# A change to a kernel

A Trainium2 kernel in Tile for eight cores. Each change is traced through the code before it is run; then its result is given, and at the end why.

## The inputs

From the reference program:

~~~python
D_MODEL = 2048
BATCH = 1
SEQ = 256
DEPTH = 1
HEAD_DIM = 64
N_Q_HEADS = 16
N_KV_HEADS = 4
Q_PER_KV = N_Q_HEADS // N_KV_HEADS
ATTN_WIDTH = N_Q_HEADS * HEAD_DIM
KV_WIDTH = N_KV_HEADS * HEAD_DIM
WINDOW = 128
BLOCK = 128
NUM_BUCKETS = 32
MAX_EXACT = NUM_BUCKETS // 2
MAX_DISTANCE = 128
CONV_CHANNELS = D_MODEL // 2
CONV_WIDTH = 31
D_FF = ((8 * D_MODEL + 3 * 256 - 1) // (3 * 256)) * 256
EPS = 1e-6
IN_SIZES = [ATTN_WIDTH, KV_WIDTH, KV_WIDTH, CONV_CHANNELS, CONV_CHANNELS, D_MODEL, D_MODEL]
IN_WIDTH = sum(IN_SIZES)
IN_SPLITS = [int(s) for s in np.cumsum(IN_SIZES)[:-1]]
N_MOD = 6
kernel_name = "hybrid_swa_sink_conformer_conv_gated_block"
_drawn_inputs = setup_float32
def setup_float32(seed: int = 0) -> dict:
    key = jax.random.key(0)
    ks = jax.random.split(key, 24)
    nrm = lambda k, shape, s: jax.random.normal(k, shape, jnp.float32) * s
    d = D_MODEL
    return {
        "x": nrm(ks[0], (BATCH, SEQ, d), 1.0),
        "c": nrm(ks[1], (BATCH, d), 1.0),
        "w_ada": nrm(ks[2], (DEPTH, d, N_MOD * d), 0.5 * d ** -0.5),
        "b_ada": nrm(ks[3], (DEPTH, N_MOD * d), 0.02),
        "norm_mix_g": 1.0 + nrm(ks[4], (DEPTH, d), 0.02),
        "w_in": nrm(ks[5], (DEPTH, d, IN_WIDTH), d ** -0.5),
        "q_norm_g": 1.0 + nrm(ks[6], (DEPTH, HEAD_DIM), 0.02),
        "k_norm_g": 1.0 + nrm(ks[7], (DEPTH, HEAD_DIM), 0.02),
        "attn_sinks": nrm(ks[8], (DEPTH, N_Q_HEADS), 0.5),
        "rel_bias": nrm(ks[9], (NUM_BUCKETS, N_Q_HEADS), 0.5),
        "w_attn_out": nrm(ks[10], (DEPTH, ATTN_WIDTH, d), ATTN_WIDTH ** -0.5),
        "conv_w": nrm(ks[11], (DEPTH, CONV_WIDTH, CONV_CHANNELS), CONV_WIDTH ** -0.5),
        "conv_b": nrm(ks[12], (DEPTH, CONV_CHANNELS), 0.02),
        "conv_ln_g": 1.0 + nrm(ks[13], (DEPTH, CONV_CHANNELS), 0.02),
        "conv_ln_b": nrm(ks[14], (DEPTH, CONV_CHANNELS), 0.02),
        "w_conv_out": nrm(ks[15], (DEPTH, CONV_CHANNELS, d), CONV_CHANNELS ** -0.5),
        "w_mix_out": nrm(ks[16], (DEPTH, d, d), d ** -0.5),
        "norm_ffn_g": 1.0 + nrm(ks[17], (DEPTH, d), 0.02),
        "w_ffn_in": nrm(ks[18], (DEPTH, d, 2 * D_FF), d ** -0.5),
        "w_ffn_out": nrm(ks[19], (DEPTH, D_FF, d), D_FF ** -0.5),
    }
def setup_float32(seed=0):
    import zlib
    import numpy as np
    out = dict(_drawn_inputs(seed))
    spreads = {}
    factors = {'b_ada': 2.994,
     'norm_mix_g': 8.0,
     'q_norm_g': 8.0,
     'k_norm_g': 8.0,
     'attn_sinks': 139.947,
     'rel_bias': 3.959,
     'conv_b': 8.0,
     'conv_ln_g': 29.52,
     'conv_ln_b': 30.882,
     'norm_ffn_g': 8.0}
    for name, (base, spread) in spreads.items():
        noise = np.random.default_rng([zlib.crc32(name.encode()), seed]).standard_normal(out[name].shape)
        drawn = base * np.exp(spread * noise) if base else spread * noise
        out[name] = __import__('jax').numpy.asarray(drawn.astype(out[name].dtype))
    for name, factor in factors.items():
        out[name] = (out[name] * factor).astype(out[name].dtype)
    return out
def setup_inputs():
    return {k: jnp.asarray(v).astype(jnp.bfloat16) for k, v in setup_float32(0).items()}
~~~

## The kernel

This version passes the check below.

~~~python
import math
import numpy as np
import ml_dtypes
import concourse.bass as bass
import concourse.tile as tile
from concourse import mybir
from concourse.kernels.custom_comms.operand import get_peer_info
from concourse.libnrt import PhysicalAddress
from concourse.replica_groups import get_cc_xor_peer_info, logical_to_physical_core_id
F32 = mybir.dt.float32
BF = mybir.dt.bfloat16
ACT = mybir.ActivationFunctionType
ALU = mybir.AluOpType
AX = mybir.AxisListType
ET = mybir.EngineType
D = 2048
NCORE = 8
FF = 5632
FS = FF // NCORE
EPS = 1e-6
ALL8 = ("core_a", "core_b", "hbm")
OWN = ("hbm", "core_a", "core_b")
NEG = -1e30
def input_shard_spec():
    last2 = (None, ALL8)
    own2, own3 = (None, OWN), (None, None, OWN)
    return {
        "x": (None, None, "hbm"),
        "norm_mix_g": own2,
        "norm_ffn_g": own2,
        "attn_sinks": last2,
        "rel_bias": last2,
        "conv_w": (None, None, ALL8),
        "conv_b": last2,
        "conv_ln_g": last2,
        "conv_ln_b": last2,
        "w_attn_out": own3,
        "w_conv_out": own3,
        "w_mix_out": own3,
        "w_ffn_out": own3,
    }
def block_of(r):
    return (r & 1) * 4 + (r >> 1)
def _buckets():
    n = np.arange(128)
    nf = np.maximum(n, 1).astype(np.float32)
    large = 16 + (np.log(nf / np.float32(16)) / np.float32(math.log(128 / 16)) * np.float32(16)).astype(np.int32)
    large = np.minimum(large, 31)
    return np.where(n < 16, n, large)
def _constants():
    ident = np.eye(128, dtype=np.float32)
    anti = ident[::-1]
    hot = np.zeros((128, 384), np.float32)
    bk = _buckets()
    for j in range(384):
        dist = 255 - j
        if 0 <= dist < 128:
            hot[bk[dist], j] = 1.0
        else:
            hot[32, j] = NEG
    return np.concatenate([ident, anti, hot], axis=1).astype(ml_dtypes.bfloat16)
def kernel(tc, ins, outs):
    nc = tc.nc
    out = outs[0]
    pe, dve, act, pool, sp = nc.tensor, nc.vector, nc.scalar, nc.gpsimd, nc.sync
    groups = [list(range(NCORE))]
    cbf = _constants()
    cbf_d = nc.inline_tensor(cbf, name="cbf")
    fscr = nc.dram_tensor("fscr", [2, 384], BF)
    with (
        tc.sbuf_pool(name="wp", bufs=1) as wp,
        tc.sbuf_pool(name="ap", bufs=1) as ap,
        tc.sbuf_pool(name="tp", bufs=2) as tp,
        tc.psum_pool(name="pp", bufs=6) as pp,
        tc.psum_pool(name="ps", bufs=2) as ps,
        tc.manual_schedule(engines={ET.PE, ET.Activation, ET.DVE, ET.SP, ET.Pool}),
    ):
        inflight = []
        depth = [4]
        def sp_after(ins_, prev, why):
            tc.add_manual_dep(
                ins_.ins, prev.ins.name,
                mybir.DependencyInfo(mybir.DependencyClass.Sync, mybir.DependencyReason.DATA),
                reason=why,
            )
        def stream(dst, src, after=None):
            ins_ = sp.dma_start(out=dst, in_=src)
            if after is not None:
                sp_after(ins_, after, "exchange first")
            if len(inflight) >= depth[0]:
                sp_after(ins_, inflight[-depth[0]], "stream depth")
            inflight.append(ins_)
        def kview(src, rows0, rows):
            return src[rows0:rows0 + rows, :].rearrange("(k p) c -> p k c", p=128)
        ada_off = {1: 0, 0: 8192, 2: 61440, 4: 69632, 3: 77824, 5: 69632}
        P1 = ap.tile([16, 128], BF, name="P1")
        PB = ap.tile([16, 128], BF, name="PB")
        P2 = ap.tile([34, 128], BF, name="P2")
        P3 = ap.tile([2, 128], BF, name="P3")
        xf = wp.tile([128, 2, 1024], BF, name="xf", offset=77824)
        xnT = wp.tile([128, 8, 256], BF, name="xnT", offset=61440)
        xsrc = ins["x"][0].rearrange("(t p) c -> t p c", p=128)
        act.dma_start(out=xf[:, 0, :], in_=xsrc[0])
        act.dma_start(out=xf[:, 1, :], in_=xsrc[1])
        act.dma_start(out=P1[0:16, :], in_=ins["c"].rearrange("o (k p) -> (o k) p", p=128))
        cb = ap.tile([128, 256], BF, name="cb")
        hotb = ap.tile([33, 384], BF, name="hotb")
        act.dma_start(out=cb[:, 0:128], in_=cbf_d[:, 0:128])
        pid = sp.partition_id()
        par = pid % 2
        own = par * 4 + pid // 2
        apar = act.partition_id() % 2
        vpar = dve.partition_id() % 2
        ppid = pool.partition_id()
        onesf = ap.tile([128, 128], F32, name="onesf")
        dve.memset(onesf[:], 1.0)
        mhalf = ap.tile([128, 8], F32, name="mhalf")
        dve.memset(mhalf[:], -0.5)
        rinvb = ap.tile([128, 257], F32, name="rinvb")
        dve.memset(rinvb[:], 1.0)
        zeros = ap.tile([128, 257], BF, name="zeros")
        dve.memset(zeros[:], 0.0)
        upad = ap.tile([128, 286], BF, name="upad")
        dve.memset(upad[:], 0.0)
        warm = ap.tile([128, 1], F32, name="warm")
        act.activation(warm[:], onesf[:, 0:1], ACT.Square)
        tg = ap.tile([128, 2, 512], F32, name="tg")
        st = ap.tile([128, 2, 2], F32, name="st")
        rb = ap.tile([33, 2], BF, name="rb")
        dve.memset(rb[32:33, :], 1.0)
        snk = ap.tile([128, 2], BF, name="snk")
        def late_params():
            pool.dma_start(out=hotb[:], in_=cbf_d[0:33, 256:640])
            pool.dma_start(out=cb[:, 128:256], in_=cbf_d[:, 128:256])
            pool.dma_start(out=rb[0:32, :], in_=ins["rel_bias"][:, :], allow_slow_non_contiguous=True)
            pool.dma_start(out=snk[:], in_=ins["attn_sinks"][0:1, :].to_broadcast([128, 2]))
        cf = ap.tile([128, 128], F32, name="cf")
        xs = ap.tile([128, 2, 256], BF, name="xs")
        wada = {s: wp.tile([128, 16, 256], BF, name=f"wada{s}", offset=ada_off[s]) for s in (1, 0)}
        ada_src = ins["w_ada"][0]
        def load_ada(s, k4s=range(4), after=None):
            for k4 in k4s:
                stream(wada[s][:, 4 * k4:4 * k4 + 4, :],
                       kview(ada_src[:, bass.ds(own * 256 + s * D, 256)], 512 * k4, 512), after=after)
                after = None
        wcab = wp.tile([128, 8, 2, 256], BF, name="wcab", offset=16384)
        wqkv = wp.tile([128, 8, 384], BF, name="wqkv", offset=24576)
        diag = wp.tile([128, 31, 128], BF, name="diag", offset=32768)
        wg = [wp.tile([128, 16, 256], BF, name=f"wg{i}", offset=45056 + 8192 * i) for i in range(2)]
        wco = wp.tile([128, 8, 256], BF, name="wco", offset=86016)
        wao = wp.tile([128, 8, 256], BF, name="wao", offset=90112)
        wmix = wp.tile([128, 16, 256], BF, name="wmix", offset=94208)
        win = ins["w_in"][0]
        load_ada(1)
        sp.dma_start(
            out=PB[0:12, :],
            in_=ins["b_ada"].rearrange("o (s d) -> (o s) d", s=6)[:, bass.ds(own * 256, 256)].rearrange("s (h p) -> s h p", p=128),
        )
        load_ada(0)
        pair = pid // 2
        def half_rows(h, r0, rows, col, ncol):
            base = par * 1024 if h == 0 else 1024 - par * 1024
            return win[bass.ds(base + r0, rows), :][:, bass.ds(col, ncol)].rearrange("(k p) c -> p k c", p=128)
        for k4 in range(2):
            for j, c0 in enumerate((1536, 2560)):
                stream(wcab[:, 4 * k4:4 * k4 + 4, j, :], half_rows(0, 512 * k4, 512, pair * 256 + c0, 256))
        for k4 in range(2):
            stream(wqkv[:, 4 * k4:4 * k4 + 4, 0:256], half_rows(0, 512 * k4, 512, pair * 256, 256))
        for j, c0 in enumerate((1024, 1280)):
            stream(wqkv[:, :, 256 + 64 * j:320 + 64 * j], half_rows(0, 0, 1024, pair * 64 + c0, 64))
        for i, c0 in enumerate((3584, 5632)):
            for k4 in range(4):
                stream(wg[i][:, 4 * k4:4 * k4 + 4, :], half_rows(k4 // 2, 512 * (k4 % 2), 512, own * 256 + c0, 256))
        def stream_mid():
            for s in (2, 4, 3):
                wada[s] = wp.tile([128, 16, 256], BF, name=f"wada{s}", offset=ada_off[s])
            for w, nm in ((wco, "w_conv_out"), (wao, "w_attn_out")):
                for k4 in range(2):
                    stream(w[:, 4 * k4:4 * k4 + 4, :], kview(ins[nm][0], 512 * k4, 512))
            load_ada(2)
            for k4 in range(4):
                stream(wmix[:, 4 * k4:4 * k4 + 4, :], kview(ins["w_mix_out"][0], 512 * k4, 512))
            load_ada(4)
            load_ada(3, (0, 1))
        def ffn_chunks(wfi_t, c0, cn):
            wfi = ins["w_ffn_in"][0]
            for k2 in range(8):
                for i in range(2):
                    yield (wfi_t[:, 2 * k2:2 * k2 + 2, i, c0:c0 + cn],
                           kview(wfi[:, bass.ds(pid * FS + (i * FF + c0), cn)], 256 * block_of(k2), 256))
        def feed(chunks, n, after=None):
            for _ in range(n):
                stream(*next(chunks), after=after)
                after = None
        def stream_ffn_out():
            wfo = wp.tile([128, 6, 8, 256], BF, name="wfo", offset=45056)
            wfo_src = ins["w_ffn_out"][0].rearrange("(r f) c -> f r c", r=8)
            def rows(j):
                for r4 in range(2):
                    stream(wfo[:, j, 4 * r4:4 * r4 + 4, :], wfo_src[128 * j:128 * j + 128, 4 * r4:4 * r4 + 4, :])
            for j in (0, 1, 2):
                rows(j)
            stream(wfo[0:64, 5, :, :], wfo_src[640:704, :, :])
            wada[5] = wp.tile([128, 16, 256], BF, name="wada5", offset=ada_off[5])
            load_ada(5)
            rows(3)
            rows(4)
            return wfo
        ab = ap.tile([128, 4], F32, name="ab")
        abp = ap.tile([128, 4, 4], F32, name="abp")
        ssum = ap.tile([128, 2], F32, name="ssum")
        srecv = ap.tile([128, 2], F32, name="srecv")
        crecv = ap.tile([128, 512], F32, name="crecv")
        qrecv = ap.tile([128, 2, 256], F32, name="qrecv")
        aball = ap.tile([128, 8, 4], F32, name="aball")
        h16 = [ap.tile([128, 8, 256], BF, name=f"h16{i}") for i in range(2)]
        sall = ap.tile([128, 8, 4], F32, name="sall")
        usend = ap.tile([128, 256], BF, name="usend")
        uall = ap.tile([128, 8, 256], BF, name="uall")
        asend = ap.tile([128, 256], BF, name="asend")
        aall = ap.tile([128, 8, 256], BF, name="aall")
        msend = [ap.tile([128, 2, 128], BF, name=f"msend{h}") for h in range(2)]
        mallb = ap.tile([128, 2, 8, 256], BF, name="mallb")
        mall = [mallb[:, t] for t in range(2)]
        x1send = [ap.tile([128, 2, 129 - t], BF, name=f"x1send{t}") for t in range(2)]
        x1all = [ap.tile([128, 8, 258 - 2 * t], BF, name=f"x1all{t}") for t in range(2)]
        r1col = ap.tile([128, 2], F32, name="r1col")
        r1all = ap.tile([128, 8, 2], F32, name="r1all")
        sqx = ap.tile([128, 2, 256], BF, name="sqx")
        onesb = ap.tile([128, 1], BF, name="onesb")
        gsend = [ap.tile([128, 384 if j == 3 else 256], BF, name=f"gsend{j}") for j in range(5)]
        g35 = mallb[:].rearrange("p t r f -> p (t r f)")[:, 0:3072].rearrange("p (r f) -> p r f", r=8)
        gall = [h16[0][:], h16[1][:], uall[:], g35, aall[:]]
        osend = [ap.tile([128, 256], BF, name=f"osend{t}") for t in range(2)]
        oall = [x1all[t][:].rearrange("p r f -> p (r f)")[:, 0:2048].rearrange("p (r f) -> p r f", r=8) for t in range(2)]
        identb = cb[:, 0:128]
        antib = cb[:, 128:256]
        identf = cf[:, :]
        dve.memset(onesb[:], 1.0)
        def rsqrt_pool(dst, src, n, nm):
            pool.tensor_tensor(dst, src, mhalf[:, 0:n], op=ALU.pow)
        shared = [aball[:], srecv[:], crecv[:], qrecv[:], h16[0][:], h16[1][:], sall[:], uall[:], aall[:], mallb[:], x1all[0][:], x1all[1][:],
                  r1all[:]]
        with tc.collective(replica_groups=groups, shared_outs=shared, sems=20) as cc:
            nsem = [0]
            def gather(o, i, pat):
                s = cc.sems[nsem[0]]
                nsem[0] += 1
                inc = cc.remote_dma_broadcast_einops(o, i, remote_sem=s, repeat=pat)
                cc.wait_inc(s, inc, acquire=[o])
            def swap(o, i):
                s = cc.sems[nsem[0]]
                nsem[0] += 1
                for arm in tc.SwitchCoreId([ET.Pool], n=128):
                    p = get_cc_xor_peer_info(arm.logical, 1)
                    cc.remote_dma(o, i, remote_sem=s, pid=p.peer_pid, routing_id=p.peer_routing_id, dma_engine_mask=p.peer_dma_mask)
                cc.wait_inc(s, 16, acquire=[o])
            def address(arm, r):
                lg = arm.logical - arm.logical % 8 + r
                return PhysicalAddress.from_phys(logical_to_physical_core_id(lg, 0), node_id=arm.pa.node_id)
            def collect(o, i):
                s = cc.sems[nsem[0]]
                nsem[0] += 1
                for arm in tc.SwitchCoreId([ET.Pool], n=128):
                    r = arm.logical % 8
                    root = address(arm, 0)
                    p = get_peer_info(arm.pa, root)
                    cc.remote_dma(o[:, block_of(r), :], i, remote_sem=s, pid=p.peer_pid, routing_id=p.peer_routing_id, dma_engine_mask=p.peer_dma_mask)
                    if r == 0:
                        inc = sum(bin(get_peer_info(address(arm, q), root).peer_dma_mask).count("1") for q in range(8))
                        cc.wait_inc(s, inc, acquire=[o])
            pool.dma_start(out=PB[12:14, :], in_=ins["norm_mix_g"].rearrange("o (k p) -> (o k) p", p=128))
            pool.dma_start(out=PB[14:16, :], in_=ins["norm_ffn_g"].rearrange("o (k p) -> (o k) p", p=128))
            pool.dma_start(out=P2[0:31, :], in_=ins["conv_w"][0])
            pool.dma_start(out=P2[31:32, :], in_=ins["conv_b"][:, :])
            pool.dma_start(out=P2[32:33, :], in_=ins["conv_ln_g"][:, :])
            pool.dma_start(out=P2[33:34, :], in_=ins["conv_ln_b"][:, :])
            ms = ap.tile([128, 2], F32, name="ms")
            rin = ap.tile([128, 2], F32, name="rin")
            PT = ap.tile([128, 68], F32, name="PT")
            th = ap.tile([128, 16], F32, name="th")
            cact = ap.tile([128, 16], BF, name="cact")
            convw = ap.tile([128, 31], F32, name="convw")
            lnh = ap.tile([128, 2], F32, name="lnh")
            def taps(eng, j0, j1):
                for j in range(j0, j1):
                    if eng is act:
                        act.activation(diag[:, j, :], identb, ACT.Copy, scale=convw[:, j:j + 1])
                    else:
                        eng.tensor_scalar(diag[:, j, :], identb, convw[:, j:j + 1], None, op0=ALU.mult)
            def row_stats(t):
                act.activation(tg[:, 0, :], xf[:, t, 0:512], ACT.Square, accum_out=st[:, t, 0:1])
                jd = tp.tile([128, 512], BF, name="junk", bufs=1)
                dve.scalar_tensor_tensor(jd[:], xf[:, t, 512:1024], 1.0, xf[:, t, 512:1024], op0=ALU.mult, op1=ALU.mult,
                                         accum_out=st[:, t, 1:2])
            def normalise(t):
                dve.tensor_scalar(xf[:, t, :], xf[:, t, :], rin[:, t:t + 1], None, op0=ALU.mult)
            def transpose_x(t):
                tq = pp.tile([128, 8, 128], BF, name="tq", tag="acc")
                for k in range(8):
                    pe.transpose(tq[:, k, :], xf[:, t, 128 * k:128 * k + 128], identb)
                dve.tensor_copy(xnT[:, 0:4, 128 * t:128 * t + 128], tq[:, 0:4, :])
                act.copy(xnT[:, 4:8, 128 * t:128 * t + 128], tq[:, 4:8, :])
            def heat(n):
                scratch = pp.tile([128, 256], F32, name="heat", tag="acc")
                for _ in range(n):
                    pe.matmul(scratch[:], zeros[:, 0:128], zeros[:, 0:256], start=True, stop=True)
            heat(16)
            def own_slice(t):
                pool.tensor_copy(xs[:, t, :], xf[:, t, bass.ds((ppid // 2) * 256, 256)])
            row_stats(0)
            row_stats(1)
            dve.tensor_tensor(ssum[:], st[:, :, 0], st[:, :, 1], op=ALU.add)
            swap(srecv[:], ssum[:])
            own_slice(0)
            own_slice(1)
            for i, nm in enumerate(("q_norm_g", "k_norm_g")):
                for h in range(2):
                    pool.dma_start(out=P3[i:i + 1, 64 * h:64 * h + 64], in_=ins[nm][:, :])
            ptp = ps.tile([128, 16], BF, name="ptp", tag="sm")
            pe.transpose(ptp[:], P1[:], identb[0:16, 0:16])
            dve.tensor_copy(PT[:, 0:16], ptp[:])
            heat(13)
            act.activation(th[:], PT[:, 0:16], ACT.Tanh, scale=0.5)
            dve.scalar_tensor_tensor(th[:], th[:], 1.0, PT[:, 0:16], op0=ALU.add, op1=ALU.mult)
            dve.tensor_scalar(cact[:], th[:], 0.5, None, op0=ALU.mult)
            dve.tensor_tensor(ms[:], ssum[:], srecv[:], op=ALU.add)
            dve.tensor_scalar(ms[:], ms[:], 1.0 / D, EPS, op0=ALU.mult, op1=ALU.add)
            rsqrt_pool(rin[:], ms[:], 2, "rin")
            def modulation(s, nm):
                pm = ps.tile([128, 2], F32, name=nm, tag="sm")
                for hf in range(2):
                    for k in range(16):
                        pe.matmul(pm[:, hf:hf + 1], wada[s][:, k, 128 * hf:128 * hf + 128], cact[:, k:k + 1],
                                  start=(k == 0), stop=(k == 15))
                return pm
            mods = ap.tile([128, 6, 2], F32, name="mods")
            def add_bias(s, pm):
                dve.tensor_tensor(mods[:, s, :], pm[:], PT[:, 16 + 2 * s:18 + 2 * s], op=ALU.add)
            def scale_of(dst, s, g0):
                dve.scalar_tensor_tensor(dst, mods[:, s, :], 1.0, PT[:, g0:g0 + 2], op0=ALU.add, op1=ALU.mult)
            pm1 = modulation(1, "pm1")
            ptb = ps.tile([128, 16], BF, name="ptb", tag="sm")
            pe.transpose(ptb[:], PB[:], identb[0:16, 0:16])
            dve.tensor_copy(PT[:, 16:32], ptb[:])
            add_bias(1, pm1)
            scale_of(ab[:, 0:2], 1, 28)
            heat(13)
            for t in range(2):
                normalise(t)
            pm0 = modulation(0, "pm0")
            dve.tensor_tensor(ab[:, 2:4], pm0[:], PT[:, 16:18], op=ALU.add)
            gather(aball[:], ab[:], "R p f -> S p R f")
            for t in range(2):
                transpose_x(t)
            ptp2 = ps.tile([128, 34], BF, name="ptpb", tag="sm")
            pe.transpose(ptp2[:], P2[:], identb[0:34, 0:34])
            dve.tensor_copy(PT[:, 32:66], ptp2[:])
            dve.tensor_scalar(convw[:], PT[:, 32:63], 0.5, None, op0=ALU.mult)
            dve.tensor_scalar(lnh[:], PT[:, 64:66], 0.5, None, op0=ALU.mult)
            taps(dve, 12, 16)
            heat(3)
            pwarm = pp.tile([128, 512], F32, name="pwarm", tag="acc")
            for i in range(6):
                pe.matmul(pwarm[:], zeros[:, 0:128], xnT[:, 0:2, :].rearrange("p k t -> p (k t)"), start=True, stop=True)
            def hT(k):
                return h16[k // 8][:, k % 8, :]
            dve.tensor_copy(abp[:].rearrange("p (o q) f -> p o q f", o=1),
                            aball[:].rearrange("p (q h) f -> p h q f", h=2)[:, bass.ds(vpar, 1), :, :])
            for k in range(8):
                sc_, sh_ = abp[:, k // 2, k % 2:k % 2 + 1], abp[:, k // 2, 2 + k % 2:3 + k % 2]
                if k % 3 == 2:
                    act.activation(hT(k), xnT[:, k, :], ACT.Identity, bias=sh_, scale=sc_)
                else:
                    dve.tensor_scalar(hT(k), xnT[:, k, :], sc_, sh_, op0=ALU.mult, op1=ALU.add)
            late_params()
            swap(h16[1][:].rearrange("p k t -> p (k t)"), h16[0][:].rearrange("p k t -> p (k t)"))
            taps(pool, 19, 25)
            taps(dve, 16, 19)
            taps(act, 4, 12)
            dve.tensor_copy(cf[:], identb)
            stream_mid()
            pc = [pp.tile([128, 2, 256], F32, name=f"pc{j}", tag="acc") for j in range(2)]
            for blk in range(2):
                for k in range(8):
                    for j in range(2):
                        pe.matmul(pc[j][:, blk, :], wcab[:, k, j, 128 * blk:128 * blk + 128], hT(k), start=(k == 0), stop=(k == 7))
            pb = ps.tile([2, 384], F32, name="pb", tag="sm")
            pe.matmul(pb[:], rb[:], hotb[:], start=True, stop=True)
            csend = tg[:, 0, :]
            act.copy(csend[:, 256:512], pc[1][:, bass.ds(1 - apar, 1), :].rearrange("p o f -> p (o f)"))
            dve.tensor_copy(csend[:, 0:256], pc[0][:, bass.ds(1 - vpar, 1), :].rearrange("p o f -> p (o f)"))
            swap(crecv[:], csend)
            brow = ap.tile([2, 384], BF, name="brow")
            dve.tensor_copy(brow[:], pb[:])
            pool.dma_start(out=fscr[:, :], in_=brow[:])
            bias = ap.tile([128, 2, 256], BF, name="bias")
            for h in range(2):
                v = fscr[h:h + 1, 0:1]
                toe = bass.AP(tensor=v.tensor, offset=v.offset, ap=[[1, 128], [1, 256]])
                pool.dma_start(out=bias[:, h, :], in_=toe)
            taps(pool, 25, 31)
            pq = [pp.tile([128, 384], F32, name=f"pq{t}", tag="acc") for t in range(2)]
            qsend = tg[:, 1, :].rearrange("p (t f) -> p t f", t=2)
            qs = ap.tile([128, 2, 256], F32, name="qs")
            for t in range(2):
                for k in range(8):
                    pe.matmul(pq[t][:], hT(k)[:, 128 * t:128 * t + 128], wqkv[:, k, :], start=(k == 0), stop=(k == 7))
                act.copy(qsend[:, t, 0:128], pq[t][:, bass.ds(128 - apar * 128, 128)])
                act.copy(qsend[:, t, 128:256], pq[t][:, 256:384])
            swap(qrecv[:].rearrange("p t f -> p (t f)"), tg[:, 1, :])
            def qkv_sum(t):
                dve.tensor_tensor(qs[:, t, 0:128], pq[t][:, bass.ds(vpar * 128, 128)], qrecv[:, t, 0:128], op=ALU.add)
                dve.tensor_tensor(qs[:, t, 128:256], pq[t][:, 256:384], qrecv[:, t, 128:256], op=ALU.add)
            ptq = ps.tile([128, 2], BF, name="ptq", tag="sm")
            pe.transpose(ptq[:], P3[:], identb[0:2, 0:2])
            dve.tensor_copy(PT[:, 66:68], ptq[:])
            qg = ap.tile([128, 1], F32, name="qg")
            dve.tensor_scalar(qg[:], PT[:, 66:67], 0.125, None, op0=ALU.mult)
            kg = PT[:, 67:68]
            snf = ap.tile([128, 2], F32, name="snf")
            dve.tensor_copy(snf[:], snk[:])
            nsnf = ap.tile([128, 2], F32, name="nsnf")
            dve.tensor_scalar(nsnf[:], snk[:], -1.0, None, op0=ALU.mult)
            xTp = ps.tile([128, 2, 256], BF, name="xTp", tag="sm")
            for kk in range(2):
                for t in range(2):
                    pe.transpose(xTp[:, kk, 128 * t:128 * t + 128], xs[:, t, 128 * kk:128 * kk + 128], identb)
            xT = ap.tile([128, 2, 256], F32, name="xT")
            act.copy(xT[:], xTp[:])
            pg = [pp.tile([128, 512], F32, name=f"pg{i}", tag="acc") for i in range(2)]
            def gate(i, q0, q1):
                for kk, k in [(q // 16, q % 16) for q in range(q0, q1)]:
                    pe.matmul(pg[i][:, 256 * kk:256 * kk + 256], wg[i][:, k, 128 * kk:128 * kk + 128], hT(k),
                              start=(k == 0), stop=(k == 15))
            def gate_tanh(i):
                act.activation(tg[:, i, :], pg[i][:], ACT.Tanh, scale=0.5)
            gate(0, 0, 12)
            cs = [ap.tile([128, 256], F32, name=f"cs{j}") for j in range(2)]
            for j in (1, 0):
                dve.tensor_tensor(cs[j][:], pc[j][:, bass.ds(vpar, 1), :].rearrange("p o f -> p (o f)"),
                                  crecv[:, 256 * j:256 * j + 256], op=ALU.add)
            tb = tp.tile([128, 256], F32, name="tb")
            act.activation(tb[:], cs[1][:], ACT.Tanh, scale=0.5)
            dve.scalar_tensor_tensor(upad[:, 30:286], tb[:], 1.0, cs[0][:], op0=ALU.add, op1=ALU.mult)
            pv = pp.tile([128, 256], F32, name="pv", tag="acc")
            acc = ap.tile([128, 256], F32, name="cacc")
            dve.tensor_scalar(acc[:], upad[:, 0:256], convw[:, 0:1], PT[:, 63:64], op0=ALU.mult, op1=ALU.add)
            for j in range(1, 4):
                dve.scalar_tensor_tensor(acc[:], upad[:, j:j + 256], convw[:, j:j + 1], acc[:], op0=ALU.mult, op1=ALU.add)
            for j in range(4, 31):
                pe.matmul(pv[:], diag[:, j, :], upad[:, j:j + 256], start=(j == 4), stop=(j == 30))
            wfi_t = wp.tile([128, 16, 2, 704], BF, name="wfi", offset=0)
            wfi1 = ffn_chunks(wfi_t, 0, 384)
            wfi2 = ffn_chunks(wfi_t, 384, 320)
            vb = ap.tile([128, 2, 64], BF, name="vb")
            ssq = ap.tile([128, 2, 3], F32, name="ssq")
            rq = ap.tile([128, 2, 3], F32, name="rq")
            qk = []
            def qk_stats(t):
                sq = tp.tile([128, 192], F32, name="sq")
                act.activation(sq[:], qs[:, t, 0:192], ACT.Square)
                dve.tensor_reduce(ssq[:, t, :], sq[:].rearrange("p (g d) -> p g d", d=64), axis=AX.X, op=ALU.add)
                dve.tensor_scalar(ssq[:, t, :], ssq[:, t, :], 1.0 / 64, EPS, op0=ALU.mult, op1=ALU.add)
                rsqrt_pool(rq[:, t, :], ssq[:, t, :], 3, "rq")
                act.copy(vb[:, t, :], qs[:, t, 192:256])
            def qk_scale(t):
                q_ = tp.tile([128, 256], F32, name="qk")
                dve.tensor_tensor(q_[:, 0:128].rearrange("p (h d) -> p h d", d=64), qs[:, t, 0:128].rearrange("p (h d) -> p h d", d=64),
                                  rq[:, t, 0:2].rearrange("p (h o) -> p h o", o=1).to_broadcast([128, 2, 64]), op=ALU.mult)
                dve.tensor_scalar(q_[:, 128:192], qs[:, t, 128:192], rq[:, t, 2:3], None, op0=ALU.mult)
                act.activation(q_[:, 192:256], qs[:, t, 128:192], ACT.Copy, scale=rq[:, t, 2:3])
                qk.append(q_)
            qkv_sum(0)
            qk_stats(0)
            qkv_sum(1)
            vs = ap.tile([128, 256], F32, name="vs")
            dve.tensor_tensor(vs[:], pv[:], acc[:], op=ALU.add)
            vsb = ap.tile([128, 512], BF, name="vsb")
            dve.tensor_copy(vsb[:, 0:256], vs[:])
            act.activation(vsb[:, 256:512], vs[:], ACT.Square)
            gate(0, 12, 17)
            pst = ps.tile([128, 4], F32, name="pst", tag="sm")
            for i in range(4):
                pe.matmul(pst[:, i:i + 1], vsb[:, 128 * i:128 * i + 128], onesb[:], start=True, stop=True)
            scol = ap.tile([128, 4], F32, name="scol")
            dve.tensor_copy(scol[:], pst[:])
            gather(sall[:], scol[:], "R p f -> S p R f")
            qk_stats(1)
            gate(0, 17, 32)
            qk_scale(0)
            qk_scale(1)
            qkT = []
            for i, gn_ in ((1, kg), (0, qg[:])):
                pt = ps.tile([128, 256], F32, name="pqk", tag="sm")
                for t in range(2):
                    pe.transpose(pt[:, 128 * t:128 * t + 128], qk[t][:, 128 * i:128 * i + 128], identf)
                d_ = ap.tile([128, 256], F32, name=f"qkT{i}")
                if i == 1:
                    act.activation(d_[:], pt[:], ACT.Copy, scale=gn_)
                else:
                    dve.tensor_scalar(d_[:], pt[:], gn_, None, op0=ALU.mult)
                qkT.append(d_)
            kT, qT = qkT
            gate_tanh(0)
            gate(1, 0, 4)
            lcol = ap.tile([128, 4], F32, name="lcol")
            dve.tensor_reduce(lcol[:], sall[:].rearrange("p r f -> p f r"), axis=AX.X, op=ALU.add)
            dve.tensor_scalar(lcol[:], lcol[:], 1.0 / 1024, None, op0=ALU.mult)
            lv = ap.tile([128, 4], F32, name="lv")
            dve.tensor_tensor(lv[:, 0:2], lcol[:, 0:2], lcol[:, 0:2], op=ALU.mult)
            dve.tensor_tensor(lv[:, 0:2], lcol[:, 2:4], lv[:, 0:2], op=ALU.subtract)
            dve.tensor_scalar(lv[:, 0:2], lv[:, 0:2], 0.0, EPS, op0=ALU.max, op1=ALU.add)
            lr = ap.tile([128, 4], F32, name="lr")
            rsqrt_pool(lr[:, 0:2], lv[:, 0:2], 2, "lr")
            sc = []
            for b in range(2):
                nk = 128 * (b + 1)
                s_ = [pp.tile([128, 256], F32, name=f"sc{b}{h}", tag="acc") for h in range(2)]
                for h in range(2):
                    pe.matmul(s_[h][:, 0:nk], qT[64 * h:64 * h + 64, 128 * b:128 * b + 128], kT[64 * h:64 * h + 64, 0:nk],
                              start=True, stop=False)
                for h in range(2):
                    pe.matmul(s_[h][:, 0:nk], antib, bias[:, h, 256 - nk:256], start=False, stop=True)
                sc.append(s_)
            mx = ap.tile([128, 5, 4], F32, name="mx")
            pr, prb, prT = {}, {}, {}
            def softmax_exp(b):
                nk = 128 * (b + 1)
                u2 = slice(2 * b, 2 * b + 2)
                for h in range(2):
                    dve.tensor_reduce(mx[:, 0, 2 * b + h:2 * b + h + 1], sc[b][h][:, 0:nk], axis=AX.X, op=ALU.max)
                dve.scalar_tensor_tensor(mx[:, 1, u2], mx[:, 0, u2], -1.0, nsnf[:], op0=ALU.mult, op1=ALU.min)
                dve.tensor_tensor(mx[:, 2, u2], mx[:, 1, u2], snf[:], op=ALU.add)
                for h in range(2):
                    pr[b, h] = tp.tile([128, 256], F32, name="pr", bufs=4)
                    act.activation(pr[b, h][:, 0:nk], sc[b][h][:, 0:nk], ACT.Exp, bias=mx[:, 1, 2 * b + h:2 * b + h + 1],
                                   accum_out=mx[:, 3, 2 * b + h:2 * b + h + 1])
                act.activation(mx[:, 4, u2], mx[:, 2, u2], ACT.Exp)
            def softmax_scale(b):
                nk = 128 * (b + 1)
                u2 = slice(2 * b, 2 * b + 2)
                dve.tensor_tensor(mx[:, 3, u2], mx[:, 3, u2], mx[:, 4, u2], op=ALU.add)
                dve.reciprocal(mx[:, 0, u2], mx[:, 3, u2])
                for h in range(2):
                    prb[b, h] = tp.tile([128, 256], BF, name="prb", bufs=4)
                    dve.tensor_scalar(prb[b, h][:, 0:nk], pr[b, h][:, 0:nk], mx[:, 0, 2 * b + h:2 * b + h + 1], None, op0=ALU.mult)
            def prob_transpose(b):
                ptp2 = ps.tile([128, 2, 256], BF, name="ptp2", tag="sm")
                for h in range(2):
                    for i in range(b + 1):
                        pe.transpose(ptp2[:, h, 128 * i:128 * i + 128], prb[b, h][:, 128 * i:128 * i + 128], identb)
                prT[b] = tp.tile([128, 2, 256], BF, name="prT")
                dve.tensor_copy(prT[b][:, :, 0:128 * (b + 1)], ptp2[:, :, 0:128 * (b + 1)])
            softmax_exp(0)
            dve.scalar_tensor_tensor(lr[:, 2:4], lcol[:, 0:2], -1.0, lr[:, 0:2], op0=ALU.mult, op1=ALU.mult)
            pln = ps.tile([128, 512], F32, name="pln", tag="sm")
            for i in range(4):
                pe.matmul(pln[:, 128 * i:128 * i + 128], lr[:, i:i + 1].to_broadcast([128, 128]), identf, start=True, stop=True)
            gate(1, 4, 17)
            softmax_exp(1)
            z = ap.tile([128, 256], F32, name="z")
            dve.tensor_tensor(z[:], vs[:], pln[:, 0:256], op=ALU.mult)
            dve.tensor_tensor(z[:], z[:], pln[:, 256:512], op=ALU.add)
            tz = ap.tile([128, 256], F32, name="tz")
            zb = ap.tile([128, 256], F32, name="zb")
            act.activation(tz[:], z[:], ACT.Tanh, bias=lnh[:, 1:2], scale=lnh[:, 0:1])
            act.activation(zb[:], z[:], ACT.Identity, bias=lnh[:, 1:2], scale=lnh[:, 0:1])
            softmax_scale(0)
            prob_transpose(0)
            dve.scalar_tensor_tensor(usend[:], tz[:], 1.0, zb[:], op0=ALU.add, op1=ALU.mult)
            gather(uall[:], usend[:], "R p f -> S p R f")
            softmax_scale(1)
            gate(1, 17, 28)
            prob_transpose(1)
            gate(1, 28, 32)
            pa = pp.tile([128, 256], F32, name="pa", tag="acc")
            for b in range(2):
                for i in range(b + 1):
                    for h in range(2):
                        pe.matmul(pa[64 * h:64 * h + 64, 128 * b:128 * b + 128], vb[:, i, :], prT[b][:, h, 128 * i:128 * i + 128],
                                  start=(i == 0), stop=(i == b))
            last = act.copy(asend[:], pa[:])
            gather(aall[:], asend[:], "R p f -> S p R f")
            gate_tanh(1)
            load_ada(3, (2, 3), after=last)
            feed(wfi1, 4)
            tgr = tg[:].rearrange("p i (k t) -> p i k t", t=256)
            py = [pp.tile([128, 2, 2, 128], F32, name="py", tag="acc") for t in range(2)]
            mc = []
            def project(i, t, w, src):
                ts = slice(128 * t, 128 * t + 128)
                for kk in range(2):
                    for r in range(8):
                        pe.matmul(py[t][:, i, kk, :], w[:, r, 128 * kk:128 * kk + 128], src[:, r, ts], start=(r == 0), stop=(r == 7))
            for t in range(2):
                project(0, t, wco, uall)
                mc.append(tp.tile([128, 2, 128], F32, name="mc"))
                dve.scalar_tensor_tensor(mc[t][:], tgr[:, 1, :, 128 * t:128 * t + 128], 1.0, py[t][:, 0, :, :], op0=ALU.add, op1=ALU.mult)
            for t in range(2):
                project(1, t, wao, aall)
                mt = tp.tile([128, 2, 128], F32, name="mt")
                for kk in range(2):
                    dve.scalar_tensor_tensor(mt[:, kk, :], tgr[:, 0, kk, 128 * t:128 * t + 128], 1.0, py[t][:, 1, kk, :],
                                             op0=ALU.add, op1=ALU.mult)
                    last = dve.tensor_tensor(msend[t][:, kk, :], mt[:, kk, :], mc[t][:, kk, :], op=ALU.add)
                gather(mall[t], msend[t][:].rearrange("p k f -> p (k f)"), "R p f -> S p R f")
                feed(wfi1, (0, 3)[t], after=last)
            add_bias(2, modulation(2, "pm2"))
            gt2 = ap.tile([128, 2], F32, name="gt2")
            dve.tensor_scalar(gt2[:], mods[:, 2, :], 0.5, None, op0=ALU.mult)
            add_bias(4, modulation(4, "pm4"))
            Af = ap.tile([128, 2], F32, name="Af")
            scale_of(Af[:], 4, 30)
            gA = ap.tile([128, 2], F32, name="gA")
            dve.tensor_tensor(gA[:], gt2[:], Af[:], op=ALU.mult)
            xTA = ap.tile([128, 2, 256], F32, name="xTA")
            for kk in range(2):
                act.activation(xTA[:, kk, :], xT[:, kk, :], ACT.Copy, scale=Af[:, kk:kk + 1])
            add_bias(3, modulation(3, "pm3"))
            dve.tensor_copy(x1send[0][:, :, 0:1], mods[:, 3, :].rearrange("p (k o) -> p k o", o=1))
            x1 = ap.tile([128, 2, 256], F32, name="x1")
            x1n = ap.tile([128, 2, 256], F32, name="x1n")
            pm = []
            def mix(t):
                p_ = pp.tile([128, 2, 128], F32, name="pmix", tag="acc")
                ts = slice(128 * t, 128 * t + 128)
                for kk in range(2):
                    for k in range(16):
                        pe.matmul(p_[:, kk, :], wmix[:, 2 * block_of(k // 2) + k % 2, 128 * kk:128 * kk + 128], mall[t][:, k // 2, 128 * (k % 2):128 * (k % 2) + 128],
                                  start=(k == 0), stop=(k == 15))
                for kk in range(2):
                    last = dve.scalar_tensor_tensor(x1send[t][:, kk, 1 - t:129 - t], p_[:, kk, :], gA[:, kk:kk + 1], xTA[:, kk, ts],
                                                    op0=ALU.mult, op1=ALU.add)
                gather(x1all[t][:], x1send[t][:].rearrange("p k f -> p (k f)"), "R p f -> S p R f")
                pm.append(p_)
                feed(wfi1, (1, 8)[t], after=last)
            def residual(t):
                ts = slice(128 * t, 128 * t + 128)
                for kk in range(2):
                    dve.scalar_tensor_tensor(x1[:, kk, ts], pm[t][:, kk, :], gt2[:, kk:kk + 1], xT[:, kk, ts], op0=ALU.mult, op1=ALU.add)
                act.activation(sqx[:, :, ts], x1[:, :, ts], ACT.Square)
            def residual_rows(t):
                px = ps.tile([128, 256], F32, name="px", tag="sm")
                for kk in range(2):
                    pe.transpose(px[:, 128 * kk:128 * kk + 128], x1[:, kk, 128 * t:128 * t + 128], identf)
                act.copy(x1n[:, t, :], px[:])
            mix(0)
            residual(0)
            mix(1)
            residual_rows(0)
            residual(1)
            gtb = ap.tile([128, 256], F32, name="gtb")
            def final_gate():
                pgt = ps.tile([128, 256], F32, name="pgt", tag="sm")
                for kk in range(2):
                    pe.matmul(pgt[:, 128 * kk:128 * kk + 128], mods[:, 5, kk:kk + 1].to_broadcast([128, 128]), identf, start=True, stop=True)
                dve.tensor_copy(gtb[:], pgt[:])
            depth[0] = 5
            feed(wfi2, 16)
            depth[0] = 4
            wfo = stream_ffn_out()
            def second_norm():
                pr1 = ps.tile([128, 2], F32, name="pr1", tag="sm")
                for hf in range(2):
                    for kk in range(2):
                        pe.matmul(pr1[:, hf:hf + 1], sqx[:, kk, 128 * hf:128 * hf + 128], onesb[:], start=(kk == 0), stop=(kk == 1))
                dve.tensor_copy(r1col[:], pr1[:])
                gather(r1all[:], r1col[:], "R p f -> S p R f")
            def second_norm_scale():
                r1c = ap.tile([128, 4], F32, name="r1c")
                dve.tensor_reduce(r1c[:, 0:2], r1all[:].rearrange("p r f -> p f r"), axis=AX.X, op=ALU.add)
                dve.tensor_scalar(r1c[:, 0:2], r1c[:, 0:2], 1.0 / D, EPS, op0=ALU.mult, op1=ALU.add)
                rsqrt_pool(r1c[:, 2:4], r1c[:, 0:2], 2, "r1c")
                prb_ = ps.tile([128, 256], F32, name="prb_", tag="sm")
                for hf in range(2):
                    pe.matmul(prb_[:, 128 * hf:128 * hf + 128], r1c[:, 2 + hf:3 + hf].to_broadcast([128, 128]), identf, start=True, stop=True)
                dve.tensor_copy(rinvb[:, 1:257], prb_[:])
            def scaled(p_):
                n_ = tp.tile([128, 258], F32, name="fn", bufs=4)
                dve.tensor_tensor(n_[:, 0:257], p_[:], rinvb[:], op=ALU.mult)
                return n_
            def activate(j, gn, un, n):
                sg = tp.tile([128, 256], F32, name="sg")
                act.activation(sg[0:n, :], gn[0:n, 1:257], ACT.Silu, bias=gn[0:n, 0:1])
                if j == 5:
                    for t in range(2):
                        dve.scalar_tensor_tensor(gsend[3][64 * t:64 * t + 64, 256:384], un[64:128, 1 + 128 * t:129 + 128 * t], un[64:128, 0:1],
                                                 sg[0:64, 128 * t:128 * t + 128], op0=ALU.add, op1=ALU.mult)
                    return
                dve.scalar_tensor_tensor(gsend[j][:, 0:256], un[:, 1:257], un[:, 0:1], sg[:], op0=ALU.add, op1=ALU.mult)
                gather(gall[j], gsend[j][:], "R p f -> S p R f")
            def ffn_group(js):
                acc = {}
                for j in js:
                    for i in range(2 if j < 5 else 1):
                        acc[j, i] = pp.tile([128, 257], F32, name="pf", tag="acc")
                def mm(j, i, t, k):
                    kk = k % 2
                    w_ = 129 - t
                    cs_ = slice(129 * t, 129 * t + w_)
                    rhs = x1all[t][:, k // 2, w_ * kk:w_ * kk + w_]
                    start, stop = k == 0 and js[0] > 0, k == 15 and (t == 1 or js[0] > 0)
                    if j < 5:
                        pe.matmul(acc[j, i][:, cs_], wfi_t[:, k, i, 128 * j:128 * j + 128], rhs, start=start, stop=stop)
                    else:
                        for q in range(2):
                            pe.matmul(acc[j, 0][64 * q:64 * q + 64, cs_], wfi_t[:, k, q, 640:704], rhs, start=start, stop=stop)
                def tile_mms(t, ks):
                    for k in ks:
                        for j, i in acc:
                            if j < 5:
                                mm(j, i, t, k)
                if js[0] == 0:
                    for a_ in acc.values():
                        pe.matmul(a_[:], zeros[:, 0:128], zeros[:], start=True, stop=False)
                    tile_mms(0, range(0, 5))
                    second_norm()
                    residual_rows(1)
                    tile_mms(0, range(5, 8))
                    tile_mms(1, range(0, 8))
                    second_norm_scale()
                    tile_mms(0, range(8, 16))
                else:
                    tile_mms(0, range(16))
                for j in js:
                    if j == 5:
                        for k in range(16):
                            mm(j, 0, 0, k)
                    for i in range(2 if j < 5 else 1):
                        for k in range(8 if js[0] == 0 else 0, 16):
                            mm(j, i, 1, k)
                    if j < 5:
                        gn = scaled(acc[j, 0])
                        un = scaled(acc[j, 1])
                        activate(j, gn, un, 128)
                    else:
                        gn = scaled(acc[j, 0])
                        activate(j, gn, gn, 64)
            ffn_group((0, 1, 2))
            ffn_group((5, 3, 4))
            act.copy(wfo[64:128, 5, :, :], wfo[0:64, 5, :, :])
            po = [pp.tile([128, 256], F32, name=f"po{t}", tag="acc") for t in range(2)]
            def out_mm(t, js):
                for j in js:
                    for r in range(8):
                        pe.matmul(po[t][:], gall[j][:, r, 128 * t:128 * t + 128], wfo[:, j, r, :],
                                  start=(j == 0 and r == 0), stop=(j == 4 and r == 7))
            out_mm(0, (0, 1, 2))
            out_mm(1, (0, 1, 2))
            for r in range(8):
                for t in range(2):
                    pe.matmul(po[t][:], g35[64 * t:64 * t + 64, r, 256:384],
                              wfo[64 * t:64 * t + 64, 5, r, :], start=False, stop=False)
            add_bias(5, modulation(5, "pm5"))
            out_mm(0, (3,))
            final_gate()
            out_mm(0, (4,))
            def fin(t):
                fe = tp.tile([128, 256], F32, name="fe")
                dve.tensor_tensor(fe[:], po[t][:], gtb[:], op=ALU.mult)
                dve.tensor_tensor(osend[t][:], fe[:], x1n[:, t, :], op=ALU.add)
                collect(oall[t], osend[t][:])
            fin(0)
            out_mm(1, (3, 4))
            fin(1)
        with tc.If(pid == 0):
            for t in range(2):
                sp.dma_start(out=out[0, 128 * t:128 * t + 128, :], in_=oall[t].rearrange("p r f -> p (r f)"))
~~~

## The check

Each version is built for the chip and then run in the instruction-level simulator with its race detector on. The run must end, and the outputs must be finite and agree with the reference within bounds. A version can fail by a data race, a semaphore race, a deadlock, NaN or inf, wrong values, a read of memory that it has not written, or a refusal by the build. The simulator fills memory that was never written with NaN and refuses most reads of bytes that still belong to an earlier tile. Tile gives a tile its slot at its first write; tiles of one tag take their slots in the order in which the code first writes them, while other ready work may be reordered; a deadlock over slots is found when the kernel is built. The race detector takes semaphore waits and drains, with what follows from them, as order. Queue order serves between TensorE's matmuls and transposes, except in the row-tile case below; on another engine it does not order a compute instruction's write after an earlier compute instruction's read, whatever the distance. It also counts as data races, when nothing orders them, two engines on one PSUM bank and 32-partition quadrant, reads included; two matmuls from different row tiles of one tiling mode into one bank and quadrant; and two Pool instructions in which different Q7 cores both read or both write the same 16 partitions, the cores being counted from each operand's start partition. A wait on an engine's compute instruction covers its earlier compute instructions. Most reads of SBUF or PSUM bytes last written under another tensor's name are refused, padding included.

## Change 1, to the kernel above

~~~diff
--- before.py
+++ after.py
@@ -181,7 +181,7 @@
             for k4 in range(4):
                 stream(wmix[:, 4 * k4:4 * k4 + 4, :], kview(ins["w_mix_out"][0], 512 * k4, 512))
             load_ada(4)
-            load_ada(3, (0, 1))
+            load_ada(3, (0,))
         def ffn_chunks(wfi_t, c0, cn):
             wfi = ins["w_ffn_in"][0]
             for k2 in range(8):
@@ -583,8 +583,11 @@
             last = act.copy(asend[:], pa[:])
             gather(aall[:], asend[:], "R p f -> S p R f")
             gate_tanh(1)
-            load_ada(3, (2, 3), after=last)
-            feed(wfi1, 4)
+            load_ada(3, (1, 2, 3), after=last)
+            feed(wfi1, 3)
+            add_bias(2, modulation(2, "pm2"))
+            gt2 = ap.tile([128, 2], F32, name="gt2")
+            dve.tensor_scalar(gt2[:], mods[:, 2, :], 0.5, None, op0=ALU.mult)
             tgr = tg[:].rearrange("p i (k t) -> p i k t", t=256)
             py = [pp.tile([128, 2, 2, 128], F32, name="py", tag="acc") for t in range(2)]
             mc = []
@@ -606,9 +609,6 @@
                     last = dve.tensor_tensor(msend[t][:, kk, :], mt[:, kk, :], mc[t][:, kk, :], op=ALU.add)
                 gather(mall[t], msend[t][:].rearrange("p k f -> p (k f)"), "R p f -> S p R f")
                 feed(wfi1, (0, 3)[t], after=last)
-            add_bias(2, modulation(2, "pm2"))
-            gt2 = ap.tile([128, 2], F32, name="gt2")
-            dve.tensor_scalar(gt2[:], mods[:, 2, :], 0.5, None, op0=ALU.mult)
             add_bias(4, modulation(4, "pm4"))
             Af = ap.tile([128, 2], F32, name="Af")
             scale_of(Af[:], 4, 30)
@@ -619,6 +619,7 @@
                 act.activation(xTA[:, kk, :], xT[:, kk, :], ACT.Copy, scale=Af[:, kk:kk + 1])
             add_bias(3, modulation(3, "pm3"))
             dve.tensor_copy(x1send[0][:, :, 0:1], mods[:, 3, :].rearrange("p (k o) -> p k o", o=1))
+            heat(6)
             x1 = ap.tile([128, 2, 256], F32, name="x1")
             x1n = ap.tile([128, 2, 256], F32, name="x1n")
             pm = []
@@ -634,7 +635,7 @@
                                                     op0=ALU.mult, op1=ALU.add)
                 gather(x1all[t][:], x1send[t][:].rearrange("p k f -> p (k f)"), "R p f -> S p R f")
                 pm.append(p_)
-                feed(wfi1, (1, 8)[t], after=last)
+                feed(wfi1, (1, 9)[t], after=last)
             def residual(t):
                 ts = slice(128 * t, 128 * t + 128)
                 for kk in range(2):
~~~

### Trace

1. The hunks, in order.
 - `stream_mid`: `load_ada(3, (0,))` sends only the k4=0 quarter of `wada[3]` (SBUF 77824–86016).
 - After `gather(aall…)`: `load_ada(3, (1, 2, 3), after=last)`, `feed(wfi1, 3)` instead of 4, and pm2 with `gt2` now placed here (tag "sm", `mods[:, 2, :]`).
 - After the projection loops: the pm2 and `gt2` lines are removed.
 - Before `mix`: `heat(6)`, a new [128,256] F32 tile in tag "acc" (6 slots).
 - `mix`: `feed(wfi1, (1, 9)[t], …)` instead of 8.

2. Does the generator run dry, or is a chunk left unloaded? `ffn_chunks` yields 8×2 = 16 items. The old feeds are 4+0+3+1+8 = 16; the new ones are 3+0+3+1+9 = 16. The last `next` in mix(1) takes item 16, k2=7, i=1, so no StopIteration occurs and all 16 k rows of columns 0:384 are loaded. `feed(wfi2, 16)` still follows.

3. Is `wada[3]` complete? Quarters 0, then 1, 2, 3 make rows 0–2047, k indices 0–15. The tile object is created in `stream_mid` and first written there, over the `xf` bytes (77824–81920). The readers of `xf` (row_stats, own_slice, normalise, transpose_x) all precede that write in the code, so the slot waits for their release. Quarter 1 fills bytes 79872–81920 later than before, into the same live tile. `modulation(3, "pm3")` reads after all four in code, with Tile's waits on each DMA.

4. Can SP deadlock on the later quarter? Quarter 1 waits for `last = act.copy(asend[:], pa[:])`. That copy needs `pa`, hence `prT` and `vb`, none of which needs wada3 or wfi. The global order of streams is unchanged: ada3 0..3, then wfi1. So each `inflight[-4]` still names an earlier DMA, and no wait points forward. The weights pm2 needs come from `load_ada(2)` in `stream_mid`, ahead of the wait on `last`. The wait on `msend` (`feed(wfi1, (0, 3)[t], after=last)`) rests on wco, wao, uall and aall, all issued earlier. With n=0 at t=0 the loop does not run.

5. Does the earlier pm2 upset "sm"? Tiles of that tag around it are pln, ptp2(0), ptp2(1), pm2, pm4, pm3. Projections use `py` in "acc", so the order of first writes is unchanged. With two slots pm2 follows ptp2(0), read by `dve.tensor_copy(prT[b]…)` in prob_transpose(0). That DVE instruction precedes and does not depend on pm2, so the slot wait is satisfied.

6. Are pm2's operands ready, and who reads its result? `cact` and `PT[:, 20:22]` (from ptb) were written long before. `mods[:, 2, :]` is written by `add_bias(2)` and read by the `gt2` line directly after. Tile inserts the same-engine wait that the Trainium skill says VectorE needs for a read after a write. `gt2` is next used in `gA` and in `residual`, both later, under the same name. DVE now waits for pm2 before the `mc` instruction; PE runs pm2 before the projections, and pm2 itself needs nothing from that DVE work.

7. Is wada2 safe at the new place? Its bytes, 61440–69632, are overwritten by `wfo` (45056–69632) in `stream_ffn_out`, after mix(1). Moving the reader earlier lengthens the margin; the release of wada2 still gates that write.

8. Does heat's extra "acc" tile close a cycle? Order: sc00, sc01, sc10, sc11, pa, py0, py1, heat, pmix0, pmix1, then six pf. Heat takes sc10's slot, pmix0 sc11's, pmix1 pa's; the Exp reads and the `asend` copy releasing these are written earlier. The six pf take the slots last held by pg1, py0, py1, heat, pmix0, pmix1. The last two are released by residual(0) and residual(1), written before `ffn_group`. Heat's own release needs only its PE matmuls. The later five pf and two po take slots whose readers are the `scaled` calls or matmuls already written.

9. Is heat legal and clean? `zeros` is BF, [128,257], memset to 0. Output is 256 fp32 = 1 KiB in one bank, M=128, start=True, so no stale bytes are read and no result is used. Its neighbours on PE are pm3 before and pmix after, in other slots; the PSUM page of the Trainium skill says matmul writes land in issue order.

10. Remote semaphores: gather, swap and collect calls are the same in number and order, so `cc.sems` indices do not move. SBUF space gains nothing.

11. Weighing: no fault was found. The riskiest new access is heat's write into a recycled "acc" bank, closed by the Exp reads of `sc` preceding it and by Tile's slot release. The forecast is a pass, with altered timing only.

Verdict before the run: it passes the check (chance of passing: 91 in 100).

### Result

The version passed the check.

## Why change 1 passed

A near version read memory that it had not written, or went out of bounds:

~~~text
concourse.bass_interp.WorkerFailure: Worker process crashed during simulation: 1 (exit code 1), 2 (exit code 1), 3 (exit code 1), 5 (exit code 1), 6 (exit code 1), 7 (exit code 1), 8 (exit code 1)
Worker 1 raised RuntimeError: Attempt to read data for sbuf tensor wfi_1134 (id: 92) accessed memory that's uninitialized
(The other workers' errors are in this exception's `raised`, and on stderr.)
~~~

From that version to this one:

~~~diff
--- before.py
+++ after.py
@@ -636,5 +636,5 @@
                 gather(x1all[t][:], x1send[t][:].rearrange("p k f -> p (k f)"), "R p f -> S p R f")
                 pm.append(p_)
-                feed(wfi1, (1, 8)[t], after=last)
+                feed(wfi1, (1, 9)[t], after=last)
             def residual(t):
                 ts = slice(128 * t, 128 * t + 128)
~~~

The easiest place to break was the chunk count. `ffn_chunks` yields 8 × 2 = 16 pieces of `wfi_t` columns 0:384, two k rows and one i each. The change lowers the first feed to `feed(wfi1, 3)`, so the later feeds must total 13. They do: `(0, 3)[t]` gives 3 and `(1, 9)[t]` gives 10, so 3+3+10 = 16.

The near version differs only in `(1, 8)[t]`: 3+0+3+1+8 = 15. Its generator stops one piece short, leaving k2=7, i=1, that is `wfi_t[:, 14:16, 1, 0:384]`, unwritten. No other line loads it, since `wfi2` starts at column 384. `ffn_group((0, 1, 2))` reads `wfi_t[:, k, i, 128 * j:128 * j + 128]` up to k=15, i=1, j=2, so a read there is the access behind "sbuf tensor wfi_1134 … accessed memory that's uninitialized". The deciding rule comes from the check's text and the message: a matmul may not read unwritten bytes.

The moved pm2 reads `wada[2]`, already loaded by `load_ada(2)`.

On a chip. No chip run of this version is shown, and a pass in the simulator leaves that open.

The trace in hindsight. The forecast was right. Step 2 decided it: 16 pieces against 16 feeds, which the near version's 15 confirms. Step 5 holds: the order is pln, ptp2(0), ptp2(1), pm2, so with two slots pm2 takes the slot of ptp2(0), and the release named is right. Step 8 is right in its count of five pf and two po, since the second group has j=5 once and j=3, 4 twice, but false in "or matmuls already written": the readers of those slots are the `scaled` calls alone. The pass settles the doubts over slots and the delayed quarter of `wada[3]` for the simulator.

To carry over. When a change moves work between feeds of a shared chunk generator, add up every feed against the pieces it yields, since one too few leaves weights unwritten for a later matmul.
